# A change to a kernel

A Trainium2 kernel in raw Bass. Each change is traced through the code before it is run; then its result is given, and at the end why.

## The inputs

From the reference program:

~~~python
D_MODEL = 1024
BATCH = 1
SEQ = 512
DEPTH = 1
CHUNK = 64
D_MIX = D_MODEL
HEAD_DIM = 64
ATT_WIDTH = 3 * D_MIX // 8
ATT_HEADS = ATT_WIDTH // HEAD_DIM
ATT_PAST_CHUNKS = 8
ATT_BAND = (ATT_PAST_CHUNKS + 1) * CHUNK
REL_CLIP = 128
ML_WIDTH = 3 * D_MIX // 8
ML_HEADS = ML_WIDTH // HEAD_DIM
CONV_WIDTH = 4
GLA_WIDTH = D_MIX - ATT_WIDTH - ML_WIDTH
GLA_HEADS = 4
GLA_DV = GLA_WIDTH // GLA_HEADS
GLA_DK = GLA_DV // 2
GLA_KW = GLA_HEADS * GLA_DK
GLA_RANK = 16
GLA_TAU = 16.0
IN_SPLITS = (ATT_WIDTH, ATT_WIDTH, ATT_WIDTH, ATT_WIDTH,
             ML_WIDTH, ML_WIDTH, ML_WIDTH, ML_WIDTH, ML_HEADS, ML_HEADS, ML_WIDTH,
             GLA_KW, GLA_KW, GLA_WIDTH, GLA_RANK, GLA_WIDTH)
D_IN = sum(IN_SPLITS)
EPS = 1e-6
NEG = -1e30
MLA_HEADS = 8
QK_NOPE_DIM = 64
QK_ROPE_DIM = 32
QK_HEAD_DIM = QK_NOPE_DIM + QK_ROPE_DIM
V_HEAD_DIM = 64
Q_LORA_RANK = 256
KV_LORA_RANK = 128
ROPE_THETA = 10000.0
Q_BLOCK = 128
MLA_OUT = MLA_HEADS * V_HEAD_DIM
RWKV_HEADS = 8
def setup_inputs(seed=0):
    out = dict(first_inputs(seed))
    for name, value in second_inputs(seed + 1).items():
        if name != "x":
            out[name + "_2"] = value
    return out
def setup_inputs(seed=0):
    import zlib
    import numpy as np
    out = dict(_drawn_inputs(seed))
    spreads = {}
    factors = {'b_alpha': 2.772,
     'rel_bias': 7.004,
     'q_norm_g_2': 3.966,
     'kv_norm_g_2': 3.301,
     'mla_out_g_2': 4.472,
     'rwkv_w2_2': 8.0,
     'rwkv_a0_2': 4.002,
     'rwkv_a2_2': 4.034,
     'rwkv_k_k_2': 8.0,
     'rwkv_k_a_2': 5.991,
     'rwkv_gn_g_2': 6.605,
     'rwkv_gn_b_2': 7.302,
     'router_b_2': 3.964,
     'exp_b1_2': 8.0,
     'exp_b2_2': 6.427,
     'ln2_g_2': 2.809,
     'ln2_b_2': 2.863}
    for name, (base, spread) in spreads.items():
        noise = np.random.default_rng([zlib.crc32(name.encode()), seed]).standard_normal(out[name].shape)
        drawn = base * np.exp(spread * noise) if base else spread * noise
        out[name] = __import__('jax').numpy.asarray(drawn.astype(out[name].dtype))
    for name, factor in factors.items():
        out[name] = (out[name] * factor).astype(out[name].dtype)
    return out
~~~

## The kernel

This version passes the check below. Parts that the changes do not touch are left out, as marked.

~~~python
import math
from contextlib import ExitStack
import concourse.bass as bass
import concourse.mybir as mybir
import numpy as np
ALU = mybir.AluOpType
ACT = mybir.ActivationFunctionType
AX = mybir.AxisListType
F32 = mybir.dt.float32
BF16 = mybir.dt.bfloat16
F32R = mybir.dt.float32r
I32 = mybir.dt.int32
U32 = mybir.dt.uint32
P = 128
SEQ = 512
D = 1024
TT = SEQ // P
DT = D // P
# ... lines 19 to 63 left out
        self.sem = nc.alloc_semaphore(name=name)
# ... lines 65 to 72 left out
        self.sem = nc.alloc_semaphore(name=name)
# ... lines 74 to 82 left out
        self.banks = ctx.enter_context(nc.psum_tensor("banks", [P, NBANK, 512], F32))
# ... lines 84 to 113 left out
class Carve:
# ... lines 115 to 117 left out
    def __call__(self, *shape):
        n = 1
        for d in shape:
# ... lines 121 to 123 left out
        assert self.at <= self.flat.shape[1], self.at
        if len(shape) == 1:
            return piece
        names = " ".join("abcde"[i] for i in range(len(shape)))
        sizes = {"abcde"[i]: d for i, d in enumerate(shape[1:], 1)}
# ... lines 129 to 279 left out
def mixers(c, A, mod, b1_parts, unused_rows, y, vec, rows_in, ahead):
# ... lines 281 to 322 left out
    sum_at, sum_taken_at = {}, {}
    for q in range(6 * D // 512):
# ... lines 325 to 327 left out
        sum_at[at_m] = q
# ... lines 329 to 351 left out
    as_ready, as_max, probs, at_turned, at_copied = (own("att_scores"), own("att_max"), own("att_probs"), own("att_turned"),
                                                     own("att_copied"))
    ao_ready, ao_taken = own("att_out"), own("att_out_taken")
# ... lines 355 to 358 left out
    row_in, row_done, row_stored = [own(f"ada_b_{i}_in", 16) for i in range(2)], own("mod_rows_done"), own("mod_stored", 16)
    with ExitStack() as ctx:
        def sb(name, shape, dt=F32):
            return ctx.enter_context(nc.sbuf_tensor(name, shape, dt))
        ahead["base"] = nc.sbuf_base
        hn = sb("hnT_parts", [P, 2, DT, SEQ], F32R)
# ... lines 365 to 415 left out
        with nc.Block("mixers") as block:
# ... lines 417 to 451 left out
                    if n == 24:
                        sp.wait_ge(go_ready.sem, TT)
                        load_bias(0)
                        load_bias(1)
                    if n in (32, 33, 35):
                        load_bias({32: 2, 33: 3, 35: 4}[n])
                load_bias(5)
                sp.wait_ge(mo_ready.sem, MH)
                for n, landed_ahead in enumerate(ahead["landed"]):
                    sp.dma_start(ahead["place"][:, n], ahead["sources"][n]).then_inc(landed_ahead.sem, 16)
            @block.gpsimd
            def _(pool):
                nc.gpsimd.memset(c.ident[:], 0.0)
                c.pool(pool, nc.gpsimd.memset(c.ones[:], 1.0))
                nc.gpsimd.affine_select(out=c.ident[:], in_=c.ident[:], compare_op=ALU.not_equal, fill=1.0,
                                        base=0, pattern=[[-1, P]], channel_multiplier=1).then_inc(ident_ready.sem, 1)
                def load_half(i):
                    q, half = divmod(i, 2)
                    if i >= 2:
                        pool.wait_ge(half_added.sem, i - 1)
                    pool.dma_start(w_m[:, half, :, :],
                                   ada[:, 4 * half:4 * half + 4, q * 512:(q + 1) * 512]).then_inc(w_in[half].sem, 16)
                def load_row(q):
                    pool.dma_start(row[:, q % 2, :], A["ada_b_2"][:, q * 512:(q + 1) * 512]).then_inc(row_in[q % 2].sem, 16)
                def store_row(q):
                    pool.wait_ge(row_done.sem, q + 1)
                    pool.dma_start(mod_rows[:, q * 512:(q + 1) * 512], row[:, q % 2, :]).then_inc(row_stored.sem, 16)
                    pool.wait_ge(row_stored.sem, 16 * (q + 1))
                for m in (c.upper, c.upper_strict):
                    nc.gpsimd.memset(m[:], 1.0)
                nc.gpsimd.memset(c.zeros[:], 0.0)
                nc.gpsimd.memset(qm, 0.0)
                nc.gpsimd.memset(v_m[:, :, :, HD:HD + 1], 1.0)
                nc.gpsimd.memset(bound[:], 0.0)
                c.pool(pool, nc.gpsimd.memset(pick, 0.0))
                nc.gpsimd.affine_select(out=c.upper[:], in_=c.upper[:], compare_op=ALU.is_ge, fill=0.0,
                                        base=0, pattern=[[1, P]], channel_multiplier=-1)
                nc.gpsimd.affine_select(out=c.upper_strict[:], in_=c.upper_strict[:], compare_op=ALU.is_gt, fill=0.0,
                                        base=0, pattern=[[1, P]], channel_multiplier=-1)
                nc.gpsimd.affine_select(out=bound[:, 0:P], in_=bound[:, 0:P], compare_op=ALU.is_ge, fill=NEG,
                                        base=0, pattern=[[1, P]], channel_multiplier=-1)
                nc.gpsimd.affine_select(out=pick, in_=pick, compare_op=ALU.not_equal, fill=1.0, base=0,
                                        pattern=[[-1, H], [0, P]], channel_multiplier=1).then_inc(filled.sem, 1)
                def mask_corner(h):
                    pool.wait_ge(bias_in[h % 2].sem, 16 * (h // 2 + 1))
                    nc.gpsimd.memset(bias[0:CHUNK, h % 2, SEQ - CHUNK:SEQ], NEG).then_inc(bias_ready.sem, 1)
                def add_half(i):
                    q, half = divmod(i, 2)
                    w, a = w_m[:, half, :, :], acc[:, q % 2, :]
                    pool.wait_ge(half_scaled.sem, i + 1)
                    c.pool(pool, nc.gpsimd.tensor_tensor(w[:, 0:2, :], w[:, 0:2, :], w[:, 2:4, :], ALU.add))
                    if half == 0:
                        if q >= 2:
                            pool.wait_ge(summed.sem, q - 1)
                        last = nc.gpsimd.tensor_tensor(a, w[:, 0, :], w[:, 1, :], ALU.add)
                    else:
                        c.pool(pool, nc.gpsimd.tensor_tensor(w[:, 0, :], w[:, 0, :], w[:, 1, :], ALU.add))
                        last = nc.gpsimd.tensor_tensor(a, a, w[:, 0, :], ALU.add)
                    last.then_inc(half_added.sem, 1)
                    pool.wait_ge(half_added.sem, i + 1)
                load_half(0)
                load_row(0)
                load_row(1)
                for i in range(1, len(half_pieces)):
                    load_half(i)
                    if i >= 21:
                        mask_corner(i - 19)
                    add_half(i - 1)
                    if i % 2 == 0 and i >= 4:
                        store_row(i // 2 - 2)
                        load_row(i // 2)
                    if i == 18:
                        mask_corner(0)
                        mask_corner(1)
                mask_corner(5)
                add_half(len(half_pieces) - 1)
                store_row(6 * D // 512 - 2)
                store_row(6 * D // 512 - 1)
                for i, row_of in enumerate((A["final_g"], mod[D:2 * D], mod[0:D], A["emb_ln_g_2"], A["emb_ln_b_2"])):
                    pool.dma_start(vec[:, i, :], over_partitions(row_of, D)).then_inc(rows_in.sem, 16)
# ... lines 532 to 537 stand in the diff
                    taken[0] = (signal.sem, n)
                def quarter(n, g, q, b):
                    kind = groups[g][0]
                    if b == 0:
                        pe.wait_ge(lo_ready.sem, n + 1)
                    if g == 0 and b == 0:
                        pe.wait_ge(hn_lo.sem, max(2 * q + 2, TT if q == 0 else 0))
                    if q == 0:
                        before = [h for h in range(g) if nbank[h] > b]
                        if before:
                            pe.wait_ge(evacuated.sem, offset[before[-1]] + b + 1)
                    for kk in range(2):
                        k = 2 * q + kk
                        for p, r in ((0, 1), (0, 0), (1, 0)):
                            w = parts[:, n % PLACES, p if kind == FEATURES else r, kk, :]
                            if kind == FEATURES:
                                left, right, out = w[:, b * P:(b + 1) * P], hn[:, r, k, :], c.banks[:, b, :]
                            else:
                                left, right, out = hn[:, p, k, tile(b)], w[:, 0:width[g]], c.banks[:, b, 0:width[g]]
                            last = nc.tensor.matmul(out, left, right, start=(k == 0 and r == 1), stop=(k == DT - 1 and p == 1))
                    if q == 3:
                        last.then_inc(products.sem, 1)
                    elif b == nbank[g] - 1:
                        last.then_inc(used.sem, 1)
                def turn_gates():
                    pe.wait_ge(evacuated.sem, offset[2])
                    for bank, at, n in ((4, GW, RANK), (5, GW + RANK, H), (6, GW + RANK + H, H)):
                        for t in range(TT):
                            last = nc.tensor.transpose(c.banks[0:n, bank, tile(t)], tok_a[:, t, at:at + n], c.ident[:])
                    last.then_inc(g_turned.sem, 1)
                def alpha():
                    pe.wait_ge(small_in.sem, 16 * 6)
                    pe.wait_ge(rank_ready.sem, 1)
                    own_last_bank(logs_asked, 2)
# ... lines 572 to 588 stand in the diff
                    nc.tensor.matmul(c.banks[:, 4 + t % 2, :], k_g[:, tile(t)], qm[:, t].rearrange("p h s -> p (h s)"),
                                     start=True, stop=True).then_inc(gs_ready.sem, 1)
                    if t < TT - 1:
                        if t >= 1:
                            pe.wait_ge(state_ready.sem, t)
                        nc.tensor.matmul(c.banks[:, 6, 0:GW], ktok[:, t, :], gv[:, t, :], start=True, stop=True).then_inc(kv_ready.sem, 1)
                def gla_out(t):
                    pe.wait_ge(gs_masked.sem, t + 1)
                    if t >= 1:
                        pe.wait_ge(state_ready.sem, t)
                    own_last_bank(go_taken, t + 1)
                    for h in range(GH):
                        o = c.banks[:, 7, h * GDV:(h + 1) * GDV]
                        if t >= 1:
                            nc.tensor.matmul(o, qm[:, t, h, :], st[:, (t - 1) % 2, h * GDV:(h + 1) * GDV], start=True, stop=False)
                        last = nc.tensor.matmul(o, at[:, t % 2, tile(h)], gv[:, t, h * GDV:(h + 1) * GDV], start=(t == 0), stop=True)
                    last.then_inc(go_ready.sem, 1)
                def ml_scores(i):
                    h, j = units[i]
                    if i == 0:
                        pe.wait_ge(gs_masked.sem, TT)
                        pe.wait_ge(state_ready.sem, TT - 1)
                    if j == 0:
                        pe.wait_ge(expo_ready.sem, TT * h)
                        pe.wait_ge(conv_done.sem, (3, 4, 6)[h // 2])
                        nc.tensor.matmul(c.banks[:, 4, :], pick[:, h, :], a_row, start=True, stop=True).then_inc(mr_ready.sem, 1)
                    if i >= 2:
                        pe.wait_ge(sd_ready.sem, i - 1)
                    lo = (h % 2) * HD
                    nc.tensor.matmul(c.banks[:, 5 + i % 2, j * P:SEQ], qk_m[lo:lo + HD, 3 + h // 2, tile(j)],
                                     qk_m[lo:lo + HD, h // 2, j * P:SEQ], start=True, stop=True).then_inc(ms_ready.sem, 1)
                def ml_out(h):
                    pe.wait_ge(evacuated.sem, offset[4])
                    pe.wait_ge(sd_ready.sem, TT * (h + 1))
                    own_last_bank(mo_taken, h + 1)
                    for t in range(TT):
                        for j in range(t + 1):
                            a = start[j] + (t - j) * P
                            last = nc.tensor.matmul(c.banks[:, 7, t * (HD + 1):(t + 1) * (HD + 1)], sd[:, h % 2, a:a + P],
                                                    v_m[:, j, h, :], start=(j == 0), stop=(j == t))
                    last.then_inc(mo_ready.sem, 1)
                def att_scores(i):
                    h, t = att_units[i]
                    if i == 0:
                        pe.wait_ge(evacuated.sem, offset[6])
                        pe.wait_ge(sd_ready.sem, NM)
                    if i >= 2:
                        pe.wait_ge(as_max.sem, i - 1)
                    nc.tensor.matmul(c.banks[:, 4 + i % 2, 0:(t + 1) * P], att_head(h, 0)[:, tile(t)],
# ... lines 638 to 661 stand in the diff
                    pe.wait_ge(normed.sem, t + 1)
                    for f in range(DT):
                        last = nc.tensor.transpose(c.banks[:, f, tile(t)], y[:, t, tile(f)], c.ident[:])
                        if t == TT - 1:
                            last.then_inc(turned_in.sem, 1)
                for m in range(stop_at):
                    if m < end:
                        quarter(*quarters[m])
                    if m == gates_at:
                        turn_gates()
                    if m == gates_at + 2:
                        alpha()
                    if m == cols_at:
                        pe.wait_ge(filled.sem, 1)
                        turn_cols()
                    if m == cols_at + 5:
                        turn_keys()
                    for t in range(TT):
                        if m == tile_at[t]:
                            gla_scores(t)
                        if m == tile_at[t] + 2:
                            gla_out(t)
                    if m in ml_step:
                        i = ml_step[m]
                        if i < NM:
                            ml_scores(i)
                        if i % TT == 2 and i >= TT:
# ... lines 689 to 704 stand in the diff
                for n in range(pieces):
                    arrivals[n] = len(groups[n // 4][1]) + (arrivals[n - RAWS] if n >= RAWS else 0)
                def high(n):
                    g, q = divmod(n, 4)
                    act.wait_ge(landed[n % RAWS].sem, 16 * arrivals[n])
                    if n >= PLACES:
                        before, part = divmod(n - PLACES, 4)
                        if part == 3:
                            act.wait_ge(products.sem, offset[before + 1])
                        else:
                            act.wait_ge(used.sem, 3 * before + part + 1)
                    nc.scalar.activation(parts[:, n % PLACES, 0, :, 0:width[g]], raw[:, n % RAWS, :, 0:width[g]],
                                         ACT.Copy).then_inc(hi_ready.sem, 1)
                def copied(dst, src, scale=1.0):
                    return nc.scalar.activation(dst, src, ACT.Copy, scale=scale)
                def evacuate(g, b):
                    act.wait_ge(products.sem, offset[g] + b + 1)
                    bank = c.banks[:, b, :]
                    if g == 0:
                        last = copied(qk_g[:, b, :] if b < 2 else qk_m[:, b - 2, :], bank)
                    elif g == 1:
                        last = copied(tok_a[:, b, :], bank[:, 0:412])
                    elif g == 2:
                        last = copied(qk_m[:, 2 + b, :], bank)
                    elif g == 3:
                        act.wait_ge(filled.sem, 1)
                        copied(v_m[:, b, :, 0:HD], bank[:, 0:MW].rearrange("p (h d) -> p h d", d=HD))
                        last = copied(y[:, b, 0:P], bank[:, MW:512])
                    elif g == 4:
                        if b == 0:
                            act.wait_ge(go_ready.sem, TT)
                            act.wait_ge(state_ready.sem, TT - 1)
                        last = copied(qk_a[:, b, :], bank, HD ** -0.5 if b < 3 else 1.0)
                    elif g == 5:
                        last = copied(qk_a[:, 4 + b, :], bank)
                    elif g == 6:
                        copied(v_a[:, b, :], bank[:, 0:AW])
                        last = copied(y[:, b, P:2 * P], bank[:, AW:512])
                    elif g == 7:
                        copied(y[:, b, 2 * P:AW], bank[:, 0:P])
                        last = copied(mo[:, b, :], bank[:, P:512])
                    else:
                        last = copied(tok_e[:, b, :], bank)
                    last.then_inc(evacuated.sem, 1)
                def scale_half(i):
                    q, half = divmod(i, 2)
                    act.wait_ge(w_in[half].sem, 16 * (q + 1))
                    if i == 0:
                        act.wait_ge(c_ready.sem, 1)
                    for kk in range(4):
                        k = 4 * half + kk
                        last = nc.scalar.activation(w_m[:, half, kk, :], w_m[:, half, kk, :], ACT.Copy, scale=c_col[:, k:k + 1])
                    last.then_inc(half_scaled.sem, 1)
                def logs():
                    act.wait_ge(logs_asked.sem, 1)
                    nc.scalar.activation(mt2, mt1, ACT.Exp, scale=-1.0)
                    act.wait_ge(logs_asked.sem, 2)
                    c.act(act, nc.scalar.activation(t2, t1, ACT.Exp, scale=-1.0))
                    nc.scalar.activation(mt2, mt2, ACT.Ln, bias=1.0)
                    nc.scalar.activation(t2, t2, ACT.Ln, bias=1.0).then_inc(logs_done.sem, 1)
                def exps():
                    act.wait_ge(rows_ready.sem, 1)
                    nc.scalar.activation(mt1, m_row, ACT.Exp, scale=-1.0)
                    act.wait_ge(exps_asked.sem, 1)
                    nc.scalar.activation(t1, t1, ACT.Exp, scale=1.0 / TAU)
                    nc.scalar.activation(t2, t2, ACT.Exp, scale=-1.0 / TAU)
                    nc.scalar.activation(into[:], by_tile(F)[:, :, MID], ACT.Exp, scale=1.0 / TAU)
                    nc.scalar.activation(outof[:], diff[:], ACT.Exp, scale=1.0 / TAU).then_inc(exps_done.sem, 1)
                def gla_take(t):
                    act.wait_ge(go_ready.sem, t + 1)
                    copied(y_gla[:, t, :], c.banks[:, 7, 0:GW]).then_inc(go_taken.sem, 1)
                def decay(i):
                    j = units[i][1]
                    act.wait_ge(expo_ready.sem, i + 1)
                    nc.scalar.activation(dec[:, i % 2, j * P:SEQ], dec[:, i % 2, j * P:SEQ], ACT.Exp).then_inc(decay_ready.sem, 1)
                def ml_take(h):
                    act.wait_ge(mo_ready.sem, h + 1)
                    o = c.banks[:, 7, 0:TT * (HD + 1)].rearrange("p (t d) -> p t d", t=TT)
                    copied(y_ml[:, :, h * HD:(h + 1) * HD], o[:, :, 0:HD])
                    copied(den[:, :, h], o[:, :, HD]).then_inc(mo_taken.sem, 1)
                def att_exp(i):
# ... lines 786 to 788 left out
                    nc.scalar.activation(place, place, ACT.Exp, bias=top[:, i:i + 1], scale=-1.0,
                                         accum_out=total[:, i:i + 1]).then_inc(probs.sem, 1)
# ... lines 791 to 807 left out
                for f in range(DT):
                    act.wait_ge(turned_in.sem, f + 1)
                    nc.scalar.activation(hn[:, 0, f, :], c.banks[:, f, :], ACT.Copy, scale=g_col[:, f:f + 1]).then_inc(hn_hi.sem, 1)
# ... lines 811 to 864 left out
            def _(dve):
# ... lines 866 to 880 left out
                def add_bias(q):
                    dve.wait_ge(summed.sem, q + 1)
                    dve.wait_ge(row_in[q % 2].sem, 16 * (q // 2 + 1))
                    v.tensor_tensor(row[:, q % 2, :], c.banks[ROW:ROW + 1, 7, :], row[:, q % 2, :], ALU.add).then_inc(row_done.sem, 1)
# ... lines 885 to 995 left out
                def att_finish(i):
                    h, t = att_units[i]
                    dve.wait_ge(probs.sem, i + 1)
# ... lines 999 to 1002 left out
                    v.scalar_tensor_tensor(out=place, in0=c.banks[:, 7, 0:HD], scalar=rinv[:, i:i + 1], in1=place,
                                           op0=ALU.mult, op1=ALU.mult).then_inc(ao_taken.sem, 1)
# ... lines 1005 to 1045 left out
                for f in range(DT):
                    dve.wait_ge(hn_hi.sem, f + 1)
                    v.scalar_tensor_tensor(out=hn[:, 1, f, :], in0=c.banks[:, f, :], scalar=g_col[:, f:f + 1], in1=hn[:, 0, f, :],
# ... lines 1049 to 1116 left out
def spread(v, n):
    return v.unsqueeze(1).broadcast_to([P, n, v.shape[-1]])
def joined(c, name, h, vec, before, after, done_with):
# ... lines 1120 to 1132 left out
    products, taken, weighted, squared = own("products"), own("products_taken"), own("rows_weighted"), own("rows_squared")
# ... lines 1134 to 1143 left out
    with ExitStack() as ctx:
        def sb(what, shape, dt=F32):
            return ctx.enter_context(nc.sbuf_tensor(name + "_" + what, shape, dt))
# ... lines 1147 to 1155 left out
        else:
            at = lambda what, shape, slots: nc.alloc_sbuf_tensor_at(name + "_" + what, shape, F32R,
# ... lines 1158 to 1167 left out
        with nc.Block(name) as block:
# ... lines 1169 to 1202 left out
            def _(pe):
# ... lines 1204 to 1207 left out
                def project(t):
                    for n in range(2):
                        bank = c.banks[:, 2 * (t % 2) + n, :]
                        if t >= 2:
                            pe.wait_ge(taken.sem, 2 * (t - 2) + n + 1)
# ... lines 1213 to 1273 left out
            def _(act):
# ... lines 1275 to 1283 left out
                def square(t, n):
                    act.wait_ge(taken.sem, 2 * t + n + 1)
# ... lines 1286 to 1327 left out
            def _(dve):
# ... lines 1329 to 1347 left out
                def take(t, n):
# ... lines 1349 to 1353 left out
                    if entering:
                        v.tensor_tensor(c.x[:, t, cols], c.x[:, t, cols], bank, ALU.add).then_inc(taken.sem, 1)
                        dve.wait_ge(taken.sem, 2 * t + n + 1)
                        v.tensor_tensor(h[:, t, cols], c.x[:, t, cols], front[:, cols], ALU.mult).then_inc(weighted.sem, 1)
                    else:
                        v.tensor_tensor(h[:, t, cols], bank, front[:, cols], ALU.mult).then_inc(taken.sem, 1)
                        dve.wait_ge(taken.sem, 2 * t + n + 1)
# ... lines 1361 to 1477 left out
def second_projection(c, A, hT, lat, raw, qT, kT, v_tok, flat, small, later, done_with):
# ... lines 1479 to 1510 left out
    for _, _, who, _ in uses:
# ... lines 1512 to 1520 left out
    with ExitStack() as ctx:
        def sb(what, shape, dt=F32):
            return ctx.enter_context(nc.sbuf_tensor("second_" + what, shape, dt))
# ... lines 1524 to 1854 left out
def rwkv_small(nc, ctx):
    def sb(name, shape):
        return ctx.enter_context(nc.sbuf_tensor(name, shape, F32))
# ... lines 1858 to 1878 left out
def attend_and_prepare(c, raw, qT, kT, v_tok, mix, small, kept, done_with):
# ... lines 1880 to 1911 left out
    scored, masked, probs, turned_p, copied_p = (own("scores"), own("masked"), own("probabilities"), own("probabilities_turned"),
                                                 own("probabilities_copied"))
    out_ready, taken = own("heads_out"), own("tile_taken")
    with ExitStack() as ctx:
        def sb(name, shape, **at):
            return ctx.enter_context(nc.sbuf_tensor(name, shape, F32, **at))
# ... lines 1918 to 1922 left out
        with nc.Block("attend_and_prepare") as block:
# ... lines 1924 to 1952 left out
            def _(pe):
# ... lines 1954 to 1959 left out
                def turn(i):
                    t = units[i][1]
                    pe.wait_ge(probs.sem, i + 1)
# ... lines 1963 to 1967 left out
                def out(i):
# ... lines 1969 to 1971 left out
                    if h == 0 and g >= 2:
                        pe.wait_ge(taken.sem, g - 1)
# ... lines 1974 to 2025 left out
            def _(act):
# ... lines 2027 to 2032 left out
                def exp(i):
                    w = (units[i][1] + 1) * P
                    act.wait_ge(masked.sem, i + 1)
                    nc.scalar.activation(s[:, i % 3, 0:w], s[:, i % 3, 0:w], ACT.Exp, scale=-1.0, bias=top[:, i:i + 1],
                                         accum_out=total[:, i:i + 1]).then_inc(probs.sem, 1)
# ... lines 2038 to 2063 left out
            def _(dve):
# ... lines 2065 to 2075 left out
                def take(g):
                    t = order[g]
                    of_tile = slice(g * NH, (g + 1) * NH)
                    dve.wait_ge(probs.sem, (g + 1) * NH)
# ... lines 2080 to 2088 left out
                    v.tensor_tensor_reduce(out=c.banks[:, 4 + g % 2, :], in0=place, in1=place, scale=1.0, scalar=0.0, op0=ALU.mult,
                                           op1=ALU.add, accum_out=stat[:, 0, t:t + 1]).then_inc(taken.sem, 1)
# ... lines 2091 to 2181 left out
    B, S = 4, 32
# ... lines 2183 to 2646 left out
def load_expert_chunk(c, A, engine, e, ch, place=None):
# ... lines 2648 to 2655 left out
def experts(c, A, h, h_rows, bias_rows, sums, gates, slots, plan, vec, out, gates_T, bias2, rb, done_with):
    nc = c.nc
    HALF = FF // 2
    with ExitStack() as ctx:
        def sb(name, shape, dt=F32):
            return ctx.enter_context(nc.sbuf_tensor(name, shape, dt))
# ... lines 2662 to 3244 left out
def kernel(**inputs):
# ... lines 3246 to 3253 left out
    A = {name: nc.dram_tensor(f"in_{name}", a.shape, mybir.dt.from_np(a.dtype), kind="ExternalInput").ap()
# ... lines 3255 to 3259 left out
~~~

## The check

Each version is built for the chip and then run in the instruction-level simulator with its race detector on. The run must end, and the outputs must be finite and agree with the reference within bounds. A version can fail by a data race, a semaphore race, a deadlock, NaN or inf, wrong values, a read of memory that it has not written, or a refusal by the build. The simulator fills memory that was never written with NaN and refuses most reads of bytes that still belong to an earlier tile.

## Change 1, to the kernel above

~~~diff
--- before.py
+++ after.py
@@ -532,6 +532,9 @@
             @block.tensor
             def _(pe):
                 taken = [None]
+                def idle(out, n):
+                    for _ in range(n):
+                        nc.tensor.matmul(out, hn[:, 0, 0, 0:P], hn[:, 0, 0, 0:out.shape[-1]], start=True, stop=True)
                 def own_last_bank(signal, n):
                     if taken[0] is not None:
                         pe.wait_ge(*taken[0])
@@ -572,17 +575,22 @@
                     nc.tensor.matmul(c.banks[:, 7, :], wa[:], rank, start=True, stop=True).then_inc(x_ready.sem, 1)
                 def turn_cols():
                     pe.wait_ge(rows_ready.sem, 1)
+                    idle(c.banks[:, 6, :], 11)
                     pe.wait_ge(exps_done.sem, 1)
                     for bank, x in ((5, mt2), (6, mt1)):
                         for t in range(TT):
                             last = nc.tensor.transpose(c.banks[:, bank, t * H:(t + 1) * H], x[:, tile(t)], c.ident[0:H, 0:H])
                     last.then_inc(cols_turned.sem, 1)
                 def turn_keys():
+                    idle(c.banks[:, 4, :], 4)
                     pe.wait_ge(scaled.sem, 1)
                     for t in range(TT):
                         last = nc.tensor.transpose(c.banks[:, 4, tile(t)], k_g[:, tile(t)], c.ident[:])
                     last.then_inc(k_turned.sem, 1)
                 def gla_scores(t):
+                    if t == 0:
+                        pe.wait_ge(*taken[0])
+                        idle(c.banks[:, 7, :], 7)
                     pe.wait_ge(k_copied.sem, 1)
                     if t >= 2:
                         pe.wait_ge(gs_masked.sem, t - 1)
@@ -638,24 +646,29 @@
                                      att_head(h, 3)[:, 0:(t + 1) * P], start=True, stop=True).then_inc(as_ready.sem, 1)
                 def att_turn(i):
                     t = att_units[i][1]
-                    pe.wait_ge(probs.sem, i + 1)
                     if i >= 1:
                         pe.wait_ge(at_copied.sem, i)
+                    idle(c.banks[:, 6, :], {0: 8, 11: 4}.get(i, 0))
+                    pe.wait_ge(probs.sem, i + 1)
                     for b in range(t + 1):
                         last = nc.tensor.transpose(c.banks[:, 6, tile(b)], s_a[:, i % 3, tile(b)], c.ident[:])
                     last.then_inc(at_turned.sem, 1)
                 def att_out(i):
                     h, t = att_units[i]
+                    own_last_bank(ao_taken, i + 1)
+                    if i == 11:
+                        idle(c.banks[:, 7, :], 4)
                     pe.wait_ge(at_copied.sem, i + 1)
                     pe.wait_ge(evacuated.sem, offset[7])
-                    own_last_bank(ao_taken, i + 1)
                     for b in range(t + 1):
                         last = nc.tensor.matmul(c.banks[:, 7, 0:HD], pT[:, i % 2, tile(b)], v_a[:, b, h * HD:(h + 1) * HD],
                                                 start=(b == 0), stop=(b == t))
                     last.then_inc(ao_ready.sem, 1)
                 def add_partitions(q):
+                    own_last_bank(row_done, q + 1)
+                    if q == 0:
+                        idle(c.banks[:, 7, :], 8)
                     pe.wait_ge(half_added.sem, 2 * q + 2)
-                    own_last_bank(row_done, q + 1)
                     nc.tensor.matmul(c.banks[0:ROW + 1, 7, :], c.ones[:, 0:ROW + 1], acc[:, q % 2, :], start=True, stop=True).then_inc(summed.sem, 1)
                 pe.wait_ge(ident_ready.sem, 1)
                 for t in range(TT):
@@ -689,16 +702,17 @@
                             ml_out(i // TT - 1)
                     if m in att_step:
                         i = att_step[m]
+                        if m in sum_at:
+                            add_partitions(sum_at[m])
                         if i < NA:
                             att_scores(i)
                         if 1 <= i <= NA:
                             att_turn(i - 1)
-                        if m in sum_at:
-                            add_partitions(sum_at[m])
                         if 2 <= i <= NA + 1:
                             att_out(i - 2)
                     elif m in sum_at:
                         add_partitions(sum_at[m])
+                idle(c.banks[:, 4, :], 12)
             @block.scalar
             def _(act):
                 arrivals = [0] * pieces
~~~

### Trace

**1. Hunks in order.**
- `idle(out, n)`: n matmuls on PE, reading `hn[:, 0, 0, ...]`, writing a whole bank.
- `turn_cols`: 11 on bank 6, between the `rows_ready` and `exps_done` waits.
- `turn_keys`: 4 on bank 4, before `scaled`.
- `gla_scores(0)`: waits `taken[0]`, then 7 on bank 7.
- `att_turn`: the `at_copied` wait precedes `probs`; idles on bank 6 at i=0 (8) and i=11 (4).
- `att_out`: `own_last_bank` comes first; 4 on bank 7 at i=11.
- `add_partitions`: `own_last_bank` comes first; 8 on bank 7 at q=0.
- Main loop: `add_partitions` moves ahead of `att_scores(i)` and `att_turn(i-1)`. After the loop, 12 on bank 4.

**2. Operands.** `hn` is `[P, 2, DT, SEQ]` F32R. Stationary is 128x128, moving 128x512, output 128x512 fp32, which is 2 KiB and one bank. The token branch of `quarter` already uses `hn[:, p, k, tile(b)]` as stationary and the feature branch uses `hn[:, r, k, :]` as moving, so both roles exist. `start=True, stop=True` makes each idle a closed group. The Trainium skill's page on PSUM says `first_mm` clears the bits of the bank on the written quadrants, so the question at each site is whether an open sum or unread data stands in that bank.

**3. Is `hn[:, 0, 0, :]` written before and intact afterwards?** If a sum comes as early as m=0, it still follows `quarter(*quarters[0])`, which waits `hn_lo >= max(2, 4) = 4`. DVE makes `hn_lo` after `hn_hi`, so slice f=0 is written. Late reads are harder: SP writes `ahead["place"]` after `mo_ready >= MH`, and `ahead["base"]` is taken just before `hn`. The definition of the place is left out. SP interleaves `load_bias(2)` with piece 32 and `load_bias(4)` with piece 35, and attention starts only after `sd_ready >= NM`. Projection of the last pieces therefore appears to overlap attention, after the ML heads. SP's printed wait before those DMAs covers only `mo_ready`, not the last `products`, so a place over `hn` would already conflict with the last quarters. The passing code therefore points to a place elsewhere.

**4. `turn_cols`, bank 6.** The earlier contents are H gate rows from `turn_gates`. Could they still be read after `rows_ready`? ACT's `exps` reads `m_row`, F, `diff`, `t1`, `t2`: all SBUF names, no bank. `rows_ready` announces rows computed from those gates. DVE's lines for this are left out, but the gates' use lies upstream of the rows. The following transposes are on PE too, and the skill's TensorE page says matmuls start and complete in program order.

**5. `turn_keys`, bank 4.** Its last writer is the rank transpose. `alpha()` at `gates_at + 2` waited `rank_ready >= 1` before using `rank`, so the copy out of bank 4 is finished when PE arrives here. `turn_cols` wrote only 5 and 6. Closed by that wait.

**6. `gla_scores(0)`, bank 7.** `taken[0]` cannot be None: `alpha` called `own_last_bank(logs_asked, 2)`, and any later sum replaced it with `(row_done.sem, q + 1)`. Waiting on that pair is exactly what the next owner does. It is not overwritten, so `gla_out(0)` waits on it again harmlessly. The wait cannot hang on something this PE code issues later: x or the sum was already issued.

**7. `att_turn`, bank 6.** At i=0 the older users are `ml_scores` on banks 5 and 6; `att_scores(0)` waited `sd_ready >= NM`, the signal that every score was consumed. At i=11 the `at_copied >= 11` wait stands before the idle, so unit 10's bank 6 has been copied. Moving `probs` below loses nothing: the transposes still follow it.

**8. `att_out`.** At i=11 `own_last_bank(ao_taken, 12)` waits the former owner, `ao_taken` 11 or a `row_done`, then idles overwrite bank 7. No release was dropped; the three waits are the same set with no signal between them, so their order alone cannot deadlock.

**9. `add_partitions(0)`.** If it precedes `alpha`, `taken[0]` is None and nothing guards bank 7 here. Bank 7 held the f=7 transposes, read by ACT and DVE until `hn_lo` 8. A quarter with q=3 waits `hn_lo >= 8`, the first at about m=12 (four banks in group 0). Formerly `half_added >= 2` also stood in front of the write. Does the first sum come before m=12? `sum_at` is computed in lines left out. The sum needs two 1 MiB loads, eight ACT scalings and Pool additions, so an early slot would stall PE; a later one is likely, but this remains open.

**10. Reordered sum.** Moving `add_partitions(q)` ahead of `att_scores(i)` adds real dependencies. Its previous owner is normally `att_out(i-3)`, already issued, needing `att_finish(i-3)`. Would DVE handle unit i's scores before that? That loop is left out; a natural skew puts finish i-3 earlier.

The Pool side: `mask_corner(3)` precedes `add_half(21)`, so sum 10 needs bias 3, and the reuse of slot 1 after head 1, unit 7. `mask_corner(5)` precedes `add_half(23)`, so sum 11 needs head 3, unit 15, released. If sum 11 sat at step i=15, PE would now wait before issuing the score Pool needs; at i >= 16 it is satisfied. The steps are not printed. Sums normally trail their halves, which favours the safe side.

**11. Trailing idle, bank 4.** The last user is `att_scores(22)` (23 goes to bank 5). `att_turn(22)` waited `probs >= 23`, and ACT's exponent takes `top` from the maximum, so the scores had been read. The next block writes banks only after this Block ends.

**12. Weighing.** No printed line gives a fault. The riskiest places are the moved sum (a cycle through Pool's `mask_corner`) and the first sum's idle on bank 7, closed by `pe.wait_ge(hn_lo.sem, ...)` if it follows q=3. Each reused bank otherwise has its consumer's wait in front. The idle values are all overwritten by groups with `start=True` or never read. The forecast is a pass, with a deadlock the leading alternative.

Verdict before the run: it passes the check (chance of passing: 77 in 100).

### Result

The version passed the check.

## Why change 1 passed

A near version failed with a data race:

~~~text
PsumBankConflict: PSUM bank conflict (core 0): DVE READ(banks) and the earlier PE WRITE(banks) both use PSUM bank 5, partitions 0-31, and nothing orders them: the earlier instruction is PE instruction #435 and engine DVE is only synchronized with PE instructions through #387.
Prior Instruction I-955 :  PE Matmult out=[dt.float32@banks_set+2816:[[4096, 128], [1, 256]]] in=[dt.float32r@hnT_parts_set:[[8192, 128], [1, 256]], dt.float32r@hnT_parts_set:[[8192, 128], [1, 128]]] start_tensor_calc=True stop_tensor_calc=True tile_size=(128, 128) tile_position=(0, 0) 
[cut]
~~~

From that version to this one:

~~~diff
--- before.py
+++ after.py
@@ -590,5 +590,6 @@
                 def gla_scores(t):
                     if t == 0:
-                        idle(c.banks[:, 5, 256:512], 10)
+                        pe.wait_ge(*taken[0])
+                        idle(c.banks[:, 7, :], 7)
                     pe.wait_ge(k_copied.sem, 1)
                     if t >= 2:
~~~

The idle matmuls in `gla_scores(0)` are the delicate spot: they write into a bank whose earlier PE result may still await its reader. This version writes bank 7 behind `pe.wait_ge(*taken[0])`. The pair comes from `own_last_bank`: `alpha` leaves `logs_asked`, 2, and a later sum leaves `row_done`, q + 1. It is the wait that any next owner of bank 7 makes. DVE's line behind `logs_asked` is left out; `add_bias`, which raises `row_done`, does read bank 7.

The near version used `idle(c.banks[:, 5, 256:512], 10)` with no wait. Its message names the PE write at offset 2816, which is 5 * 512 + 256, with 256 columns, and a DVE read of bank 5 that is ordered with PE only through #387, while the write is #435. `turn_cols` had put transposes of `mt2` at the start of bank 5, columns `t * H` onward; the read is likely of those, since its line is left out. The columns were then disjoint, but the Trainium skill's PSUM page says to guard by bank and quadrant, not by address, and the message reports a bank conflict accordingly. So the choice of unused columns protected nothing. Moving to bank 7 with its owner's wait removes that pair. The simulator pass settles nothing about the chip.

The trace in hindsight. The forecast was right. Step 6 decided it: `taken[0]` cannot be None after `alpha`, and the wait is the one that the next owner of bank 7 makes. Steps 3, 4, 9 and 10 rested on left-out lines: the place of `ahead`, the DVE reads of gate rows, `sum_at`, and DVE's attention order. In this simulated run the result settles the open doubts of steps 9 and 10: the first sum met no conflict on bank 7, and the moved sum made no cycle with `mask_corner`. It does not show which `sum_at` slots were used, nor prove step 3's inference that the place lies elsewhere; it shows only that no race was reported there.

To carry over. When filler matmuls are added to keep TensorE busy, check for each target bank that every reader of any column in it, in the same quadrants, has signalled PE first; unused columns of a bank still being read are not a safe target.
